# A change to a kernel

A Trainium2 kernel in raw Bass. Each change is traced through the code before it is run; then its result is given, and at the end why.

## The inputs

From the reference program:

~~~python
D_MODEL = 1024
BATCH = 1
SEQ = 256
DEPTH = 2
N_MIXERS = 2
N_HEADS = 8
HEAD_DIM = D_MODEL // N_HEADS
DIFF_HALF = HEAD_DIM // 2
MOBA_BLOCK = 256
MOBA_TOPK = 3
Q_BLOCK = 128
D_FF = -(-8 * D_MODEL // (3 * 256)) * 256
N_BUCKETS = 32
MAX_EXACT = N_BUCKETS // 2
MAX_DISTANCE = 2048
N_MOBA_LAYERS = (DEPTH + 1) // 2
N_DIFF_LAYERS = DEPTH // 2
RMS_EPS = 1e-6
NEG_INF = -1e30
DEPTH_2 = 1
N_MIXERS_2 = 3
CONF_CONV_WIDTH = 31
POOL_WINDOWS = (2, 4, 8, 16)
POOL_GROUPS = len(POOL_WINDOWS)
POOL_GROUP_DIM = D_MODEL // POOL_GROUPS
SHORT_CONV_WIDTH = 3
FFN_CONV_WIDTH = 3
D_FF_2 = 2816
LN_EPS = 1e-5
N_A = (DEPTH_2 + N_MIXERS_2 - 1) // N_MIXERS_2
N_B = (DEPTH_2 + N_MIXERS_2 - 2) // N_MIXERS_2
N_C = (DEPTH_2 + N_MIXERS_2 - 3) // N_MIXERS_2
_drawn_inputs = setup_inputs
def setup_inputs(seed=0):
    out = dict(first_inputs(seed))
    for name, value in second_inputs(seed + 1).items():
        if name != "x":
            out[name + "_2"] = value
    return out
def setup_inputs(seed=0):
    import zlib
    import numpy as np
    out = dict(_drawn_inputs(seed))
    spreads = {}
    factors = {'mod_b_2': 2.814,
     'norm_pre_mix_2': 5.671,
     'norm_post_mix_2': 6.04,
     'norm_pre_ffn_2': 4.676,
     'norm_post_ffn_2': 6.213,
     'a_pw1_b_2': 8.0,
     'a_dw_b_2': 7.641,
     'a_ln_g_2': 5.156,
     'a_ln_b_2': 8.0,
     'a_pw2_b_2': 8.0,
     'f_dw_b_2': 8.0}
    for name, (base, spread) in spreads.items():
        noise = np.random.default_rng([zlib.crc32(name.encode()), seed]).standard_normal(out[name].shape)
        drawn = base * np.exp(spread * noise) if base else spread * noise
        out[name] = __import__('jax').numpy.asarray(drawn.astype(out[name].dtype))
    for name, factor in factors.items():
        out[name] = (out[name] * factor).astype(out[name].dtype)
    return out
~~~

## The kernel

This version passes the check below. Parts that the changes do not touch are left out, as marked.

~~~python
from contextlib import ExitStack
import concourse.bass as bass
from concourse import mybir
F32 = mybir.dt.float32
F32R = mybir.dt.float32r
ALU = mybir.AluOpType
ACT = mybir.ActivationFunctionType
AX = mybir.AxisListType
P = 128
S = 256
D = 1024
H = 8
KT = D // P
TT = S // P
# ... lines 15 to 27 left out
MOD_STEP, MOD_WIDE = 24, 128
# ... lines 29 to 33 left out
USE = {0: (0, 0, 0, 0), 1: (4, 4, 4, 4), 2: (15, 15, 15, 4), 3: (19, 19, 19, 8),
       4: (30, 30, 30, 8), 5: (34, 34, 32, 10)}
ROWS = {0: 0, 1: 8, 2: 30, 3: 38, 5: 60}
STEPS = {1: 0, 3: 22, 4: 44, 5: 52}
HEADS = {0: 0, 2: 8}
GATE_BANK = {0: 1, 1: 0, 2: 2, 3: 0, 4: 0, 5: 0}
NI_A, NI_F, NI_C = H // 2, FT // 2, KT // 2
def build(nc, x, c, rel_bias, ada_w, ada_b, norm_g, moba_w_qkv, moba_w_o, diff_w_qkv, diff_w_o,
# ... lines 42 to 45 left out
    with ExitStack() as ctx:
# ... lines 47 to 61 left out
        xt_eps = sb("xt", [P, TT, D + 1])
        xs_pad = sb("xs", [P, TT, D + 1])
        h_hi = sb("h_hi", [P, KT, S], F32R)
        h_lo = sb("h_lo", [P, KT, S], F32R)
# ... lines 66 to 78 left out
        ssy = sb("ssy", [P, 2 * TT])
# ... lines 80 to 84 left out
        Y = ctx.enter_context(nc.psum_tensor("Y", [P, 4, 512], F32))
        work = ctx.enter_context(nc.psum_tensor("work", [P, 4, 512], F32))
        xt, xs = xt_eps[:, :, 0:D], xs_pad[:, :, 0:D]
        whi, wlo = ([half[:, u, :] for half in halves for u in range(4)] for halves in ((whi_a, whi_b), (wlo_a, wlo_b)))
        v_hi, v_lo = whi_b[:, 0:2, :], wlo_b[:, 0:2, :]
# ... lines 90 to 92 left out
        vv = mix[:, 512:1024].rearrange("p (t n) -> p t n", t=TT)
        pr = mix[:, 1024:1792].rearrange("p (c n) -> p c n", c=2)
        pT = mix[:, 1792:2176]
        oraw_eps = mix[:, 2176:2434].rearrange("p (t n) -> p t n", t=TT)
        osc_eps = mix[:, 2434:2692].rearrange("p (t n) -> p t n", t=TT)
# ... lines 98 to 119 left out
        for bank, g0, g1 in ((1, 1, 4), (2, 4, 6)):
# ... lines 121 to 147 left out
        hi = [sem(f"unit_hi{u}") for u in range(8)]
        lo = [sem(f"unit_lo{u}") for u in range(8)]
        used = [sem(f"unit_multiplied{u}") for u in range(8)]
# ... lines 151 to 174 left out
        q_ev, k_ev, s_mm, sb_done, mx_done = sem("q_ev"), sem("k_ev"), sem("s_mm"), sem("sb_done"), sem("mx_done")
        ng_done, ex_done, rc_done = sem("ng_done"), sem("ex_done"), sem("rc_done")
        p_done, pT_mm, pT_ev = sem("p_done"), sem("pT_mm"), sem("pT_ev")
        pv_mm, v_ev = sem("pv_mm"), sem("v_ev")
# ... lines 179 to 192 left out
        def need(eng, s, v):
            if not (isinstance(v, int) and v <= 0):
                eng.wait_ge(s, v)
        def sweep(eng, peel, n, s, body):
# ... lines 197 to 202 left out
            elif end > peel:
# ... lines 204 to 217 left out
        def _(sp):
            def load(u, n, src):
                need(sp, hi[u], n)
                need(sp, lo[u], n)
# ... lines 222 to 229 left out
            def unit(s, p, i, j):
# ... lines 231 to 233 left out
                elif s == 4:
# ... lines 235 to 237 left out
                load(2 * p + j, i + USE[s][p], src)
# ... lines 239 to 241 left out
            def ada_rows(layer, b2, q):
                need(sp, gemv, 48 * layer + b2 * 4 + (q - 3))
                sp.dma_start(ada_raw[:, q % 4, :],
                             ada[layer][q * P:(q + 1) * P, bass.ds(b2 * HALF, D)]).then_inc(ada_ld[q % 4], 16)
            def first_block(b):
                for q in range(KT):
                    if b and q == 0:
                        sp.wait_ge(first_mm, 1)
                    elif b:
# ... lines 251 to 264 left out
            for s in range(LAST + 1):
# ... lines 266 to 287 left out
                elif s == 4:
# ... lines 289 to 294 left out
                    pw2_pair(2, 2, USE[4][2] + 1)
                    pw2_pair(3, 3, USE[4][3] + 1)
# ... lines 297 to 299 left out
                else:
                    def ffn_loads(i, j, odd=None):
# ... lines 302 to 304 left out
                        elif isinstance(i, int) and i <= 2:
# ... lines 306 to 316 left out
                        elif more:
# ... lines 318 to 327 left out
                    if more:
# ... lines 329 to 331 left out
                        else:
                            pw2_pair(0, 2, USE[4][2])
                            pw2_pair(1, 3, USE[4][3])
                        for q in range(4, KT):
                            ada_rows(s // 2 + 1, 2 * (NBLK - 2), q)
            for t in range(TT):
                sp.wait_ge(x_ready, 2 * LAST + t + 1)
                sp.dma_start(out[0, t * P:(t + 1) * P, :], xt[:, t, :]).then_inc(stored, 16)
            sp.wait_ge(stored, 16 * TT)
        @block.gpsimd
        def _(pool):
# ... lines 343 to 350 left out
            def gains(layer):
                need(pool, x_ready, 4 * layer)
# ... lines 353 to 358 left out
            def rstd_y(s, t):
                c = slice(t, t + 1)
# ... lines 361 to 384 left out
            for s in range(LAST + 1):
                for t in range(TT):
# ... lines 387 to 393 left out
                elif s in (1, 3):
# ... lines 395 to 410 left out
                if s == 2:
                    def head_rstd(i):
                        for at in range(2 * TT):
                            t = at % TT
# ... lines 415 to 424 left out
                if s == 4:
# ... lines 426 to 437 left out
                    pool.tensor_tensor(ln_rs, ln_ms, mhalf.broadcast_to([P, TT]), ALU.pow).then_inc(lrs_done, 1)
                for t in range(TT):
                    rstd_y(s, t)
        @block.tensor
        def _(pe):
            def col_product(dst, u, n, early=None, before=None):
                pe.wait_ge(lo[u], n + 1)
                for k in range(KT):
                    if early is not None and (k % 2 == 0 or k == 1):
                        pe.wait_ge(hlo, h_parts_before(early) + (1, 2, 3, 0, 4, 0, 5)[k])
                    ws = slice(k * P, (k + 1) * P)
                    for m, (w, h) in enumerate(((whi, h_hi), (whi, h_lo), (wlo, h_hi))):
                        mm = pe.matmul(dst, w[u][:, ws], h[:, k, :], start=(k == 0 and m == 0),
                                       stop=(k == KT - 1 and m == 2))
                        if before is not None and k == 0 and m == 0:
                            mm.then_inc(before, 1)
                mm.then_inc(used[u], 1)
            def first_pair(s, units, banks, n):
                for u in units:
                    pe.wait_ge(lo[u], n + 1)
                for k in range(KT):
                    ws = slice(k * P, (k + 1) * P)
                    for c, (u, bank) in enumerate(zip(units, banks)):
                        if c == 0 and (k % 2 == 0 or k == 1):
                            pe.wait_ge(hlo, h_parts_before(s) + (1, 2, 3, 0, 4, 0, 5)[k])
                        elif k == 0:
                            pe.wait_ge(hlo, h_parts_before(s) + 2)
                        for m, (w, h) in enumerate(((whi, h_hi), (whi, h_lo), (wlo, h_hi))):
                            mm = pe.matmul(work[:, bank, 0:S], w[u][:, ws], h[:, k, :], start=(k == 0 and m == 0),
                                           stop=(k == KT - 1 and m == 2))
                        if k == KT - 1:
                            mm.then_inc(used[u], 1)
            def row_tile(a_h, a_l, u, n, t, first=False, end=False):
                pe.wait_ge(lo[u], n + 1)
                ts = slice(t * P, (t + 1) * P)
                parts = ((a_h, whi), (a_h, wlo), (a_l, whi))
                if end:
                    for f in range(2):
                        for m, (a, w) in enumerate(parts):
                            mm = pe.matmul(Y[:, 2 * t + f, :], a[:, ts], w[u][:, f * 512:(f + 1) * 512],
                                           start=False, stop=(m == 2))
                        mm.then_inc(*((used[u], 1) if t and f else (y_done, 1)))
                else:
                    for m, (a, w) in enumerate(parts):
                        for f in range(2):
                            mm = pe.matmul(Y[:, 2 * t + f, :], a[:, ts], w[u][:, f * 512:(f + 1) * 512],
                                           start=(first and m == 0), stop=False)
                    if t == TT - 1:
                        mm.then_inc(used[u], 1)
            def row_quarter(a_h, a_l, u, n, q, first=False):
                t, f = q // 2, q % 2
                pe.wait_ge(lo[u], n + 1)
                for m, (a, w) in enumerate(((a_h, whi), (a_h, wlo), (a_l, whi))):
                    mm = pe.matmul(Y[:, q, :], a[:, t * P:(t + 1) * P], w[u][:, f * 512:(f + 1) * 512],
                                   start=(first and m == 0), stop=False)
            def row_product(a_h, a_l, u, n, first=False, end=False, half_way=None):
                row_tile(a_h, a_l, u, n, 0, first, end)
                if half_way:
                    half_way()
                row_tile(a_h, a_l, u, n, 1, first, end)
            def mod_columns(s, layer, b0):
                for b in range(b0, b0 + 2):
                    pe.wait_ge(gemv, 8 * (NBLK * layer + b + 1))
                    for n in range(KT):
                        m, at = (b - b0) * KT + n, b * D + n * P
                        mm = pe.matmul(mod_bank[s][:, m * MOD_STEP:m * MOD_STEP + MOD_WIDE], acc[:, at:at + P],
                                       ones[:, 0:MOD_WIDE], start=True, stop=True)
                mm.then_inc(mod_cols, 1)
# ... lines 506 to 523 left out
            def pre_norm(s):
                if s % 2:
                    pe.wait_ge(mod_ga_used, s // 2 + 1)
                need(pe, x_ready, 2 * s)
                for t in range(TT):
                    pe.wait_ge(xs_ready, 2 * s + t + 1)
                    for k in range(KT):
# ... lines 531 to 533 left out
                        if t and s in BY_DIAGONAL:
                            mm = pe.matmul(to, xt[:, t, k * P:(k + 1) * P], xs[:, t, 0:P], start=True, stop=True)
                        else:
                            mm = pe.transpose(to, xs[:, t, k * P:(k + 1) * P], ident[:])
                        if t == TT - 1:
                            mm.then_inc(hT, 1)
            def first_columns(b):
                pe.wait_ge(first_ld(0), 16 * (b + 1))
                for n in range(KT):
                    mm = pe.matmul(mod_bank[0][:, b * KT + n:b * KT + n + 1], first_raw(0)[:, n * P:(n + 1) * P],
                                   csil[:, 0:1], start=False, stop=False)
                mm.then_inc(first_mm, 1)
            def first_sums(b):
                for n in range(KT):
                    if n == 0 and b:
                        pe.wait_ge(first_half, 1)
                    elif n == 0 or (b and n == KT // 2):
                        pe.wait_ge(gemv, 8 * (b + 1))
                    m, at = b * KT + n, b * D + n * P
                    mm = pe.matmul(mod_bank[0][:, m:m + 1], acc[:, at:at + P], ones[:, 0:1], start=False, stop=(m == 2 * KT - 1))
                if b:
                    mm.then_inc(mod_cols, 1)
            def par_columns(g):
                rows = PAR_ROWS[g]
                pe.transpose(par_bank[g], prow[0:rows, g, :], ident[0:rows, 0:rows]).then_inc(par_T, 1)
            pe.wait_ge(consts, 5)
            pe.wait_ge(c_loaded, 32)
            par_columns(0)
            pe.wait_ge(csil_ready, 1)
            pe.wait_ge(bias0_loaded, 16)
            pe.matmul(mod_bank[0][:, 0:2 * KT], bias0, ident[32:32 + 2 * KT, 32:32 + 2 * KT], start=True, stop=False)
            first_columns(0)
            pe.wait_ge(rel_loaded, 48)
            pe.matmul(Y[0:H, 0, 0:REL], relt[:], onehot, start=True, stop=True).then_inc(rel_mm, 1)
            pe.wait_ge(par_loaded, 16 * 16)
            for g in range(1, len(PAR_ROWS)):
                par_columns(g)
            pe.wait_ge(rel_row, 1)
            pe.wait_ge(cols_ready, 2)
            first_sums(0)
            first_columns(1)
            pre_norm(0)
            first_sums(1)
            def attention(s):
                hb, rb, nb, nb3 = HEADS[s], ROWS[s], USE[s][0], USE[s][3]
                def head_out_T(T, n):
                    pe.wait_ge(osn, (T - hb) * 2 + 2)
                    pe.wait_ge(v_ev, n)
                    for t in range(TT):
                        mm = pe.transpose(work[:, 1, S + t * P:S + (t + 1) * P], osc[:, t, :], ident[:])
                    mm.then_inc(oT_mm, 1)
                def probs_T(T, more=True):
                    pe.wait_ge(p_done, T * 2 + 2)
                    pe.wait_ge(q_ev, (T + 2 if more else T + 1))
                    for m in range(3):
                        mm = pe.transpose(work[:, 0, m * P:(m + 1) * P], pr[:, 0, m * P:(m + 1) * P], ident[:])
                    mm.then_inc(pT_mm, 1)
                def head_values(i, j):
                    pe.wait_ge(pT_ev, i * 2 + (hb + j + 1))
                    pe.wait_ge(v_ev, i + (hb // 2 + 1))
                    if s == 2:
                        need(pe, alo, i * 2 + (rb + j))
                    v0, v1 = (vv[:, t, j * P:(j + 1) * P] for t in range(TT))
                    if s == 0:
                        pe.matmul(work[:, 3, 0:P], v0, pT[:, 0:P], start=True, stop=True)
                        pe.matmul(work[:, 3, P:S], v0, pT[:, P:S], start=True, stop=False)
                        mm = pe.matmul(work[:, 3, P:S], v1, pT[:, S:3 * P], start=False, stop=True)
                    else:
                        pe.matmul(work[:, 1, 0:P], pT[:, 0:P], v0, start=True, stop=True)
                        pe.matmul(work[:, 1, P:S], pT[:, P:S], v0, start=True, stop=False)
                        mm = pe.matmul(work[:, 1, P:S], pT[:, S:3 * P], v1, start=False, stop=True)
                    mm.then_inc(pv_mm, 1)
                def scores(T):
                    pe.wait_ge(q_ev, T + 1)
                    pe.wait_ge(k_ev, T + 1)
                    if s == 0:
                        need(pe, sb_done, T)
                        pe.matmul(work[:, 2, 0:P], qk[:, 0:P], qk[:, S:S + P], start=True, stop=True)
                        mm = pe.matmul(work[:, 2, P:3 * P], qk[:, P:S], qk[:, S:2 * S], start=True, stop=True)
                    else:
                        need(pe, sb_done, (T - hb) * 2 + HEADS[2])
                        for g in range(2):
                            half = slice(g * 64, (g + 1) * 64)
                            pe.matmul(work[:, 2 + g, 0:P], qk[half, 0:P], qk[half, S:S + P],
                                      start=True, stop=True)
# ... lines 619 to 638 stand in the diff
                lag = 2 if s == 0 else 3
                def w_o_quarter(i, j, first):
                    pe.wait_ge(alo, i * 2 + (rb + j + 1))
                    row_quarter(a_hi[j], a_lo[j], 6 + j, i + nb3, 0, first)
                def w_o_rest(i, j, first):
                    row_quarter(a_hi[j], a_lo[j], 6 + j, i + nb3, 1, first)
                    row_tile(a_hi[j], a_lo[j], 6 + j, i + nb3, 1, first)
                def step(i, j):
                    n = i * 2 + j
                    T = n + hb
                    need(pe, pT_ev, T - 1)
                    if s and n == 0:
                        first_pair(s, (0, 2), (0, 1), nb)
                    else:
                        col_product(work[:, 0, 0:S], j, i + nb, s if n == 0 else None, used[4] if j else None)
                        if s == 0:
                            need(pe, alo, T - 1)
                        else:
                            need(pe, sb_done, n * 2 + HEADS[2])
                        col_product(work[:, 3, 0:S], 2 + j, i + nb)
                    if n >= lag:
                        w_o_quarter((n - lag) // 2, (n - lag) % 2, n == lag)
                    if s == 2 and n > 1:
# ... lines 662 to 674 stand in the diff
                T = hb + H
                if s == 0:
                    probs_T(T - 1, more=False)
                    pe.wait_ge(sb_done, H)
                    pe.wait_ge(v_ev, NI_A)
                    mod_gate_a(0)
                    head_values(NI_A - 1, 1)
                    w_o(NI_A - 1, 0)
                else:
                    w_o(NI_A - 2, 1)
                    head_out_T(T - 2, T // 2)
                    probs_T(T - 1, more=False)
                    pe.wait_ge(sb_done, 2 * H + HEADS[2])
                    pe.wait_ge(gemv, 8 * (NBLK + 3))
                    mod_gate_half(2 * D, GATE_BANK[2], 0)
                    head_values(NI_A - 1, 1)
                    w_o(NI_A - 1, 0)
                    head_out_T(T - 1, T // 2)
                    mod_gate_half(2 * D, GATE_BANK[2], 1).then_inc(mod_ga, 1)
                w_o(NI_A - 1, 1, end=True)
                pe.wait_ge(pT_ev, T)
                mod_next(s // 2)
            def gated(s):
                rb, fb, nb, nb2 = ROWS[s], STEPS[s], USE[s][0], USE[s][2]
                def down(i, j, first=False):
                    pe.wait_ge(alo, i * 2 + (rb + j + 1))
                    row_product(a_hi[j], a_lo[j], 4 + j, i + nb2, first)
                def last_down(j, t):
                    pe.wait_ge(alo, rb + FT - 1 + j)
                    row_tile(a_hi[j], a_lo[j], 4 + j, NI_F - 1 + nb2, t, end=bool(j))
                def products(i, j):
                    start = isinstance(i, int) and i == 0
                    before = i * 2 + j - 1
                    if start and j == 0:
                        first_pair(s, (0, 2), (0, 1), nb)
                        return
                    if not start:
                        if s == 5:
                            pe.wait_ge(cv_g, before)
                        else:
                            pe.wait_ge(gate_done, before + fb)
                    col_product(work[:, 2 * j, 0:S], j, i + nb)
                    if not start:
                        if s == 5:
                            pe.wait_ge(cv_u, before)
                        else:
                            pe.wait_ge(act_done, before + fb)
                    col_product(work[:, 2 * j + 1, 0:S], 2 + j, i + nb)
                products(0, 0)
                products(0, 1)
                down(0, 0, first=True)
                with pe.Fori(1, NI_F - 1) as i:
                    products(i, 0)
                    down(i - 1, 1)
                    products(i, 1)
                    down(i, 0)
                products(NI_F - 1, 0)
                down(NI_F - 2, 1)
                products(NI_F - 1, 1)
                last_down(0, 0)
                pe.wait_ge(act_done, fb + FT - 1)
                mod_gate_f(s // 2)
# ... lines 737 to 741 left out
            def conformer():
                nb, fb = USE[4][0], STEPS[4]
                def conv(i, j, half_way=None):
                    T = i * 2 + j
                    pe.wait_ge(ulo, T + 1)
                    need(pe, conv_done, T - 1)
                    for m in range(NP):
                        pe.wait_ge(diag_done, T * NP + (m + 1))
                        for n, (w, u) in enumerate(((0, u_hi), (0, u_lo), (1, u_hi))):
                            mm = pe.matmul(Y[:, j, 0:S], diag[w][:, m, :], u[j][:, m:m + S],
                                           start=(m == 0 and n == 0), stop=(m == NP - 1 and n == 2))
                        mm.then_inc(diag_used, 1)
                        if half_way and m == NP // 2:
                            half_way()
                def mean_sum(k):
# ... lines 757 to 760 left out
                    mm = pe.matmul(Y[:, 2, 0:S], ones[:], convT[:, k, :], start=(k in (0, 2)), stop=(k in (1, KT - 1)))
                    if k == 1:
                        mm.then_inc(shift_mm, 1)
                    if k == KT - 1:
                        mm.then_inc(mean_mm, 1)
                def token_sums(block, column, first=False, end=False):
                    for t in range(TT):
                        mm = pe.matmul(work[:, 2 + t, column:column + 1], block[:, t * P:(t + 1) * P], per_channel,
                                       start=first, stop=end)
                    return mm
                def step(i, j):
# ... lines 772 to 784 left out
                    elif not start:
# ... lines 786 to 805 left out
                for n, ks in enumerate(ln_squares):
# ... lines 807 to 813 left out
                    for m, k in enumerate(ks):
                        token_sums(ln_squares[ks][:, m * S:(m + 1) * S], 0, first=(k == 0))
# ... lines 816 to 819 left out
                for t in range(TT):
                    mm = pe.matmul(work[:, 3, t * P:(t + 1) * P], ln_rs[:, t:t + 1].broadcast_to([P, P]), ident[:],
                                   start=True, stop=True)
                mm.then_inc(lrs_mm, 1)
                b2_bank(1)
                for ks, tiles in (((0,), (0, 1)), ((1,), (0, 1)), ((2,), (0, 1)), ((3,), (0, 1)),
                                  ((4, 5, 6, 7), (0,)), ((4, 5, 6, 7), (1,))):
                    for t in tiles:
                        for k in ks:
                            r, j = k // 2, k % 2
                            pe.wait_ge(p_lo, k + 1 if r == 0 else r + 2)
                            row_tile(h_hi[:, k, :], h_lo[:, k, :], 4 + 2 * (r % 2) + j,
                                     USE[4][2 + r % 2] + r // 2, t, end=(k == KT - 1))
# ... lines 833 to 836 left out
            for s in range(LAST + 1):
# ... lines 838 to 844 left out
                elif s == 4:
# ... lines 846 to 849 left out
        def _(act):
            def prep(u, n):
                act.wait_ge(ld[u], n * 16 + 16)
                need(act, used[u], n)
                act.activation(whi[u], raw[:, u, :], ACT.Copy).then_inc(hi[u], 1)
            def pre_stats(s):
                if s == 0:
                    act.wait_ge(consts, 5)
                for t in range(TT):
# ... lines 859 to 870 left out
            for t in range(TT):
# ... lines 872 to 892 left out
            for t in range(TT):
# ... lines 894 to 906 left out
            def pre_norm(s):
# ... lines 908 to 917 left out
                def high(k0, k1, by_v, by_a):
                    need(act, h32v, h_parts_before(s) + by_v)
                    need(act, h32a, 3 * s + by_a)
                    act.activation(h_hi[:, k0:k1, :], x_parts(s, k0, k1), ACT.Copy).then_inc(hhi, 1)
# ... lines 922 to 931 left out
            def post_norm(s, u, n):
                for t in range(TT):
                    for f in range(2):
# ... lines 935 to 937 left out
                        else:
                            act.wait_ge(used[u], n + 1)
                        act.activation(xs[:, t, f * 512:(f + 1) * 512], Y[:, b, :], ACT.Square, scale=D ** -0.5,
                                       accum_out=ssy[:, b:b + 1]).then_inc(ssy_done, 1)
            def attention(s):
                hb, rb, nb, nb3 = HEADS[s], ROWS[s], USE[s][0], USE[s][3]
                ne = 2 if s == 0 else 4
                def probs_T(T):
                    act.wait_ge(pT_mm, T + 1)
                    need(act, pv_mm, T)
                    act.activation(pT, work[:, 0, 0:3 * P], ACT.Copy).then_inc(pT_ev, 1)
                def out_hi(i, j):
                    if s == 0:
                        act.wait_ge(pv_mm, i * 2 + (hb + j + 1))
# ... lines 952 to 955 left out
                    need(act, used[6 + j], i + nb3)
                    act.activation(a_hi[j], src, ACT.Copy, scale=by).then_inc(ahi, 1)
                def squares(T):
                    act.wait_ge(ocp, T - hb + 1)
                    act.wait_ge(eps_column, 1)
                    for t in range(TT):
                        need(act, oT_mm, T - hb)
                        act.activation(osc_eps[:, t, :], oraw_eps[:, t, :], ACT.Square,
                                       scale=0.125, accum_out=sso[:, t:t + 1]).then_inc(oss, 1)
                def step(i, j):
                    n = i * 2 + j
                    T = n + hb
                    last = n == H - 1
                    act.wait_ge(used[j], i + (nb + 1))
                    need(act, s_mm, T)
                    act.activation(qk[:, 0:S], work[:, 0, 0:S], ACT.Copy).then_inc(q_ev, 1)
                    if s == 0 or n:
                        act.wait_ge(used[2 + j], i + (nb + 1))
# ... lines 974 to 978 left out
                    first = s == 0 and n == 0
                    if first:
                        act.wait_ge(lam_seq, 2)
                        act.activation(lame, lamv, ACT.Exp).then_inc(lam_exp, 1)
                    elif not last:
# ... lines 984 to 990 left out
                    for q, (a, b) in enumerate(((0, P), (P, 3 * P))):
# ... lines 992 to 997 left out
                    elif n:
                        prep(7 - j, (n - 1) // 2 + nb3)
                    if j == 0:
                        act.wait_ge(used[5], i + (nb + 1))
                        need(act, pv_mm, T)
                        act.activation(mix[:, 512:1024], work[:, 1, :], ACT.Copy).then_inc(v_ev, 1)
                    if first:
# ... lines 1005 to 1014 left out
                T = hb + H
# ... lines 1016 to 1022 left out
            def gated(s):
                rb, fb, nb, nb2 = ROWS[s], STEPS[s], USE[s][0], USE[s][2]
                gate = gate_of[s]
                def step(i, j, more):
# ... lines 1027 to 1030 left out
                    act.wait_ge(used[j], i + (nb + 1))
# ... lines 1032 to 1050 left out
                    need(act, used[4 + j], i + nb2)
# ... lines 1052 to 1058 left out
            def conformer():
                nb, fb = USE[4][0], STEPS[4]
                gate = gate_of[4]
                for j in range(2):
                    act.wait_ge(used[6 + j], USE[4][3])
                def step(i, j, more):
# ... lines 1065 to 1081 left out
                    act.wait_ge(used[2 + j], i + (nb + 1))
# ... lines 1083 to 1094 left out
                    need(act, diag_used, T * NP - NP)
# ... lines 1096 to 1114 left out
                for j in range(2):
                    prep(6 + j, USE[4][3])
                for n, ks in enumerate(((0,), (1,), (2, 3), (4, 5), (6, 7))):
# ... lines 1118 to 1123 left out
                    hs = slice(ks[0], ks[-1] + 1)
                    act.activation(h_hi[:, hs, :], convT[:, hs, :], ACT.Copy).then_inc(p_hi, 1)
                prep(1, NI_C + nb)
                prep(3, NI_C + nb)
                for p in (2, 3):
                    for j in range(2):
                        prep(2 * p + j, USE[4][p] + 1)
            for s in range(LAST + 1):
# ... lines 1132 to 1135 left out
                if s in (1, 3):
                    prep(1, USE[s][0])
                    prep(3, USE[s][1])
                    prep(5, USE[s][2])
                else:
                    for j in range(2):
                        prep(4 + j, USE[s][2])
# ... lines 1143 to 1146 left out
                if s in (0, 2):
                    attention(s)
                    post_norm(s, 7, USE[s][3] + NI_A - 1)
                elif s == 4:
                    conformer()
                    post_norm(s, 7, USE[4][3] + 1)
                else:
                    gated(s)
                    post_norm(s, 5, USE[s][2] + NI_F - 1)
        @block.vector
        def _(dve):
            def prep(u, n):
                dve.wait_ge(hi[u], n + 1)
                dve.tensor_tensor(wlo[u], raw[:, u, :], whi[u].bitcast(F32),
                                  ALU.subtract).then_inc(lo[u], 1)
# ... lines 1162 to 1192 left out
            def pre_norm(s):
                if s:
                    for t in range(TT):
# ... lines 1196 to 1208 left out
                def low(k0, k1, n):
                    dve.wait_ge(hhi, h_parts_before(s) + n)
                    dve.tensor_tensor(h_lo[:, k0:k1, :], x_parts(s, k0, k1), h_hi[:, k0:k1, :].bitcast(F32),
# ... lines 1212 to 1241 left out
            def post_norm(s):
# ... lines 1243 to 1246 left out
                for t in range(TT):
                    for f in range(2):
                        b, fs = 2 * t + f, slice(f * 512, (f + 1) * 512)
# ... lines 1250 to 1259 left out
            def attention(s):
                hb, rb, nb, nb3 = HEADS[s], ROWS[s], USE[s][0], USE[s][3]
# ... lines 1262 to 1270 left out
                def copy_out(T):
                    dve.wait_ge(pv_mm, T + 1)
                    dve.tensor_copy(oraw, work[:, 1, 0:S].rearrange("p (t n) -> p t n", t=TT)).then_inc(ocp, 1)
                def norm_out(T):
                    for t in range(TT):
                        dve.wait_ge(ors, (T - hb) * 2 + (t + 1))
                        dve.wait_ge(ocp, T - hb + 1)
                        dve.tensor_scalar(osc[:, t, :], oraw[:, t, :],
                                          rso[:, t:t + 1], None, ALU.mult).then_inc(osn, 1)
                def softmax(T, h, biased, between):
                    ng = 1 if s == 0 else 2
                    n1 = (T - hb) * ng + (0 if s == 0 else HEADS[2])
                    dve.wait_ge(s_mm, T + 1)
                    need(dve, pT_mm, T)
# ... lines 1285 to 1291 left out
                    for q, (a, b) in enumerate(((0, P), (P, 3 * P))):
# ... lines 1293 to 1295 left out
                    dve.tensor_scalar(mneg[:, 0:2 * ng], mmax[:, 0:2 * ng], -1.0, None,
                                      ALU.mult).then_inc(ng_done, 1)
                    between()
                    n2 = (T - hb) * (2 * ng) + (0 if s == 0 else 2 * HEADS[2])
                    dve.wait_ge(ex_done, n2 + 2 * ng)
                    dve.reciprocal(mrec[:, 0:2 * ng], msum[:, 0:2 * ng]).then_inc(rc_done, 1)
                    dve.wait_ge(rc_done, T + 1)
                    if s == 0:
                        for q, (a, b) in enumerate(((0, P), (P, 3 * P))):
                            dve.tensor_scalar(pr[:, 0, a:b], pr[:, 0, a:b], mrec[:, q:q + 1], None,
                                              ALU.mult).then_inc(p_done, 1)
                        return
                    n3 = (T - hb) * 3
                    dve.tensor_scalar(lrec, mrec.rearrange("p (q g) -> p q g", g=2)[:, :, 1], lamf[:, 0:1], None,
                                      ALU.mult).then_inc(dif_seq, 1)
                    dve.wait_ge(dif_seq, n3 + 1)
                    for q, (a, b) in enumerate(((0, P), (P, 3 * P))):
                        dve.tensor_scalar(pr[:, 1, a:b], pr[:, 1, a:b], lrec[:, q:q + 1], None,
                                          ALU.mult).then_inc(dif_seq, 1)
                    for q, (a, b) in enumerate(((0, P), (P, 3 * P))):
                        dve.wait_ge(dif_seq, n3 + 2 + q)
                        dve.scalar_tensor_tensor(pr[:, 0, a:b], pr[:, 0, a:b], mrec[:, 2 * q:2 * q + 1],
                                                 pr[:, 1, a:b], ALU.mult, ALU.subtract).then_inc(p_done, 1)
                def first_attention_step(i, j):
                    n = i * 2 + j
                    last = n == H - 1
                    def sums(m0, m1):
                        for m in range(m0, m1):
                            gemv_step(0, (FIRST + m // KT) * 2, m % KT)
                    def between():
                        if n:
                            out_lo((n - 1) // 2, 1 - j)
                        if n and not last:
                            prep(j, i + (nb + 1))
                            prep(2 + j, i + (nb + 1))
                    m0, m1 = HEAD_LOADS[n], HEAD_LOADS[n + 1]
                    ahead = m0 + (m1 - m0) // 2 if 1 < n and not last else m0
                    sums(m0, ahead)
                    softmax(n + hb, n, None, between)
                    if n == 0:
                        prep(0, nb + 1)
                        prep(2, nb + 1)
                    if last:
                        sums(m0, m0 + 1)
                    prep(6 + j, i + nb3)
                    if not last:
                        sums(ahead, m1)
                        prep(4 + j, i + (nb + 1))
                def second_attention_step(i, j):
                    n = i * 2 + j
                    T = n + hb
                    last = n == H - 1
                    def between():
                        if not last:
                            if n == 2:
                                prep(6, nb3)
                            prep(j, i + (nb + 1))
                            if n != 1:
                                prep(2 + j, i + (nb + 1))
                        if n:
                            norm_out(T - 1)
                    if n == 0:
                        need(dve, s_mm, T)
                        dve.wait_ge(used[2], nb + 1)
                        dve.tensor_copy(qk[:, S:2 * S], work[:, 1, 0:S]).then_inc(k_ev, 1)
                        prep(3, USE[2][1])
                    if n > 2:
                        out_lo(i - 1, j)
                    if n == 2:
                        copy_out(T - 1)
                    softmax(T, n, (lambda: copy_out(T - 1)) if n and n != 2 else None, between)
                    if n == 1:
                        prep(2 + j, i + (nb + 1))
                        out_lo(0, 0)
                        prep(4 + j, i + (nb + 1))
                        return
                    if n:
                        prep(7 - j, (n - 1) // 2 + nb3)
                    if last:
                        return
                    for q in {0: (4,), 4: (5,), 6: (6, 7)}.get(n, ()):
                        gemv_step(1, 2 * (NBLK - 2), q)
                    prep(4 + j, i + (nb + 1))
                for i in range(NI_A):
                    for j in range(2):
                        if s == 0:
                            first_attention_step(i, j)
                        else:
                            second_attention_step(i, j)
                T = hb + H
                if s == 0:
                    gemv_step(0, 2 * 4, 6)
                    out_lo(NI_A - 1, 1)
                    gate_a(0)
                    gemv_step(0, 2 * 4, 7)
                else:
                    out_lo(NI_A - 1, 0)
                    copy_out(T - 1)
                    prep(7, NI_A - 1 + nb3)
                    norm_out(T - 1)
                    out_lo(NI_A - 1, 1)
                    gate_a(2)
            def lam_and_gain():
                dve.wait_ge(lam_loaded, 16)
                lam = lam_in.rearrange("p (a b n) -> p a b n", a=2, b=2)
                dve.tensor_tensor(lam_pr.rearrange("p (a n) -> p a n", a=2), lam[:, :, 0, :], lam[:, :, 1, :],
                                  ALU.mult).then_inc(lam_seq, 1)
                dve.wait_ge(lam_seq, 1)
                dve.tensor_reduce(lamv, lam_pr.rearrange("p (a n) -> p a n", a=2), AX.X, ALU.add).then_inc(lam_seq, 1)
                dve.wait_ge(lam_exp, 1)
                dve.tensor_tensor(lamf[:, 1:2], lame[:, 0:1], lame[:, 1:2], ALU.subtract).then_inc(lam_seq, 1)
                dve.wait_ge(lam_seq, 3)
                dve.tensor_scalar(lamf[:, 0:1], lamf[:, 1:2], LAMBDA_INIT, None, ALU.add).then_inc(lam_seq, 1)
                dve.tensor_scalar(subg, cols[:, SUB:SUB + 1], (1.0 - LAMBDA_INIT) * 2 ** 0.5, None, ALU.mult).then_inc(lam_seq, 1)
                dve.wait_ge(lam_seq, 5)
            def gated(s):
                rb, fb, nb, nb2 = ROWS[s], STEPS[s], USE[s][0], USE[s][2]
                gate = gate_of[s]
                fdw = cols[:, FDW:FDW + 8 * FT].rearrange("p (a g t) -> p a g t", a=4, g=2)
                def step(i, j, more, odd):
                    start = isinstance(i, int) and i == 0
                    t1 = i * 2 + (j + 1)
                    F = i * 2 + (fb + j)
                    def sums(q):
                        if s == 5:
                            if isinstance(i, int) and 1 <= i <= 4 and q == 0:
                                gemv_step(2, 2 * NBLK - 2, 2 * (i - 1) + j)
                        elif isinstance(i, int) and i < 2:
                            gemv_step(s // 2, 2 * NBLK - 2, 4 * i + 2 * j + q)
# ... lines 1425 to 1441 left out
                    if s == 5:
# ... lines 1443 to 1455 left out
                        dve.wait_ge(used[2 + j], i + (nb + 1))
# ... lines 1457 to 1469 left out
                    else:
# ... lines 1471 to 1474 left out
                        dve.wait_ge(used[2 + j], i + (nb + 1))
# ... lines 1476 to 1509 left out
            def conformer():
                nb, fb = USE[4][0], STEPS[4]
# ... lines 1512 to 1520 left out
                def step(i, j, more):
# ... lines 1522 to 1543 left out
                    for c, m in enumerate(range(NP, CONV)):
# ... lines 1545 to 1550 left out
                        elif c == 1 and T > 3:
                            dve.wait_ge(shift_done, 1)
                            v = dve.scalar_tensor_tensor(sums, u[:, m:m + S], w, shift, ALU.mult, ALU.subtract)
                        elif c == 1:
# ... lines 1555 to 1561 left out
                    elif not j and not start:
# ... lines 1563 to 1574 left out
                    pair = convT[:, 2 * r:2 * r + 2, :]
                    dve.scalar_tensor_tensor(pair, Y[:, 2, 0:S].unsqueeze(1).broadcast_to([P, 2, S]), -1.0 / D, pair,
                                             ALU.mult, ALU.add).then_inc(d_done, 1)
                pair = ln_squares[(4, 5)]
                dve.wait_ge(sq_done, 4)
                dve.tensor_tensor(pair[:, 0:S], pair[:, 0:S], pair[:, S:2 * S], ALU.add).then_inc(fold_done, 1)
                dve.wait_ge(mean_mm, 1)
                dve.tensor_scalar(shift, Y[:, 2, 0:S], 1.0 / P, None, ALU.mult).then_inc(delta_done, 1)
                dve.wait_ge(sq_done, len(ln_squares))
                centred(0)
                dve.wait_ge(var_mm, 1)
                dve.tensor_copy(ln_mean, work[:, 2:4, 1]).then_inc(lmean_done, 1)
                dve.wait_ge(lmean_done, 1)
                dve.tensor_tensor(ln_mean2, work[:, 2:4, 1], ln_mean, ALU.mult).then_inc(lmean_done, 1)
                dve.wait_ge(lmean_done, 2)
                dve.scalar_tensor_tensor(ln_ms, work[:, 2:4, 0], LN_EPS, ln_mean2, ALU.add,
                                         ALU.subtract).then_inc(lms_done, 1)
                centred(1)
                centred(2)
                groups = ((0,), (1,), (2, 3), (4, 5), (6, 7))
                def scale_group(n):
                    hs = slice(groups[n][0], groups[n][-1] + 1)
                    rows = len(groups[n])
                    dve.wait_ge(d_done, groups[n][-1] // 2 + 1)
                    dve.tensor_tensor(convT[:, hs, :], convT[:, hs, :],
                                      work[:, 3, 0:S].unsqueeze(1).broadcast_to([P, rows, S]),
                                      ALU.mult).then_inc(z_done, 1)
                def low_group(n):
                    hs = slice(groups[n][0], groups[n][-1] + 1)
                    dve.wait_ge(p_hi, n + 1)
                    dve.tensor_tensor(h_lo[:, hs, :], convT[:, hs, :], h_hi[:, hs, :].bitcast(F32),
                                      ALU.subtract).then_inc(p_lo, 1)
                dve.wait_ge(lrs_mm, 1)
                scale_group(0)
                scale_group(1)
                centred(3)
                low_group(0)
                scale_group(2)
                scale_group(3)
                low_group(1)
                scale_group(4)
                prep(6, USE[4][3])
                low_group(2)
                prep(7, USE[4][3])
                low_group(3)
                low_group(4)
                prep(1, NI_C + nb)
                prep(3, NI_C + nb)
                gate_a(4)
                for p in (2, 3):
                    for j in range(2):
                        prep(2 * p + j, USE[4][p] + 1)
                for q in range(4, KT):
                    gemv_step(2, 2 * (NBLK - 2), q)
            for s in range(LAST + 1):
                pre_norm(s)
                if s == 0:
                    for u in (2, 1, 3):
                        prep(u, 0)
                if s in (1, 3):
                    prep(1, USE[s][0])
                    prep(3, USE[s][1])
                    prep(5, USE[s][2])
                else:
                    for j in range(2):
                        prep(4 + j, USE[s][2])
                    if s == 4:
                        prep(3, USE[s][1])
                if s == 3:
                    dve.wait_ge(thi, 1)
                    adw = cols[:, ADW:ADW + CONV * KT].rearrange("p (c t) -> p t c", t=KT)
                    dve.tensor_tensor(tap_lo, adw, tap_hi, ALU.subtract).then_inc(tlo, 1)
                if s in (0, 2):
                    if s == 0:
                        lam_and_gain()
                        dve.wait_ge(bias_loaded, 32)
                        gemv_start(2)
                    attention(s)
                    post_norm(s)
                elif s == 4:
                    conformer()
                    post_norm(s)
                else:
                    gated(s)
                    post_norm(s)
def relative_constants():
    import math
    import numpy as np
    buckets, exact, far = 32, 16, 2048
    rel = np.arange(REL) - (REL - S)
    n = np.maximum(rel, 0)
    nf = np.maximum(n, 1).astype(np.float32)
    large = exact + (np.log(nf / np.float32(exact)) / np.float32(math.log(far / exact))
                     * np.float32(buckets - exact)).astype(np.int32)
    bucket = np.where(n < exact, n, np.minimum(large, buckets - 1))
    onehot = ((np.arange(buckets)[:, None] == bucket[None, :]) & (rel >= 0)).astype(np.float32)
    fill = np.broadcast_to(np.where(rel >= 0, 0.0, -1e30).astype(np.float32), (H, REL))
    return np.ascontiguousarray(onehot), np.ascontiguousarray(fill)
_INS = ["x", "c", "rel_bias", "ada_w", "ada_b", "norm_g", "moba_w_qkv", "moba_w_o", "diff_w_qkv",
        "diff_w_o", "diff_lambda", "diff_subln_g", "ffn_w_in", "ffn_w_out", "c_2", "mod_w_2", "mod_b_2",
        "norm_pre_mix_2", "norm_post_mix_2", "norm_pre_ffn_2", "norm_post_ffn_2", "a_pw1_w_2",
        "a_pw1_b_2", "a_dw_w_2", "a_dw_b_2", "a_ln_g_2", "a_ln_b_2", "a_pw2_w_2", "a_pw2_b_2",
        "f_up_w_2", "f_dw_w_2", "f_dw_b_2", "f_down_w_2"]
def kernel(**inputs):
    import numpy as np
    import concourse.bacc as bacc
    from concourse.bass_utils import run_bass_kernel_spmd
    nc = bacc.Bacc("TRN2", target_bir_lowering=False, num_devices=1)
    arrays, args = {}, []
    given = {name: np.ascontiguousarray(inputs[name]) for name in _INS}
    given["bucket_onehot"], given["causal_fill"] = relative_constants()
    for name, a in given.items():
        arrays[f"in_{name}"] = a
        args.append(nc.dram_tensor(f"in_{name}", a.shape, mybir.dt.from_np(a.dtype), kind="ExternalInput").ap())
    out = nc.dram_tensor("out", (1, S, D), F32, kind="ExternalOutput").ap()
    build(nc, *args, out)
    r = run_bass_kernel_spmd(nc, [arrays], core_ids=[0])
    return r.results[0]["out"]
~~~

## The check

Each version is built for the chip and then run in the instruction-level simulator with its race detector on. The run must end, and the outputs must be finite and agree with the reference within bounds. A version can fail by a data race, a semaphore race, a deadlock, NaN or inf, wrong values, a read of memory that it has not written, or a refusal by the build. The simulator fills memory that was never written with NaN and refuses most reads of bytes that still belong to an earlier tile.

## Change 1, to the kernel above

~~~diff
--- before.py
+++ after.py
@@ -619,20 +619,36 @@
                             mm = pe.matmul(work[:, 2 + g, P:3 * P], qk[half, P:S], qk[half, S:2 * S],
                                            start=True, stop=True)
                     mm.then_inc(s_mm, 1)
-                def values(T, n):
-                    pe.wait_ge(lo[4], n + 1)
-                    pe.wait_ge(lo[5], n + 1)
+                value_tiles = (0, 1) if s == 0 else (1, 0)
+                value_parts = ((h_hi, v_hi), (h_lo, v_hi), (h_hi, v_lo))
+                def value_product(t, k, m):
+                    h, w = value_parts[m]
+                    return pe.matmul(work[:, 1, t * S:(t + 1) * S], h[:, k, t * P:(t + 1) * P],
+                                     w[:, :, k * P:(k + 1) * P], start=(k == 0 and m == 0), stop=(k == KT - 1 and m == 2))
+                def value_tile(t):
+                    for k in range(KT):
+                        for m in range(3):
+                            mm = value_product(t, k, m)
+                    return mm
+                def first_values(n):
+                    for u in (4, 5):
+                        pe.wait_ge(hi[u], n + 1)
+                    for k in range(KT):
+                        for m in range(2):
+                            value_product(value_tiles[0], k, m)
+                    for u in (4, 5):
+                        pe.wait_ge(lo[u], n + 1)
+                    for k in range(KT):
+                        value_product(value_tiles[0], k, 2)
+                def values(T, n, first):
+                    if not first:
+                        pe.wait_ge(lo[4], n + 1)
+                        pe.wait_ge(lo[5], n + 1)
+                        need(pe, v_ev, n - nb + hb // 2)
+                        value_tile(value_tiles[0])
                     if s == 2:
                         need(pe, ocp, T - hb)
-                    need(pe, v_ev, n - nb + hb // 2)
-                    for t in range(TT):
-                        ts = slice(t * P, (t + 1) * P)
-                        for k in range(KT):
-                            ws = slice(k * P, (k + 1) * P)
-                            for m, (h, w) in enumerate(((h_hi, v_hi), (h_lo, v_hi), (h_hi, v_lo))):
-                                mm = pe.matmul(work[:, 1, t * S:(t + 1) * S], h[:, k, ts], w[:, :, ws],
-                                               start=(k == 0 and m == 0), stop=(k == KT - 1 and m == 2))
-                    mm.then_inc(used[5], 1)
+                    value_tile(value_tiles[1]).then_inc(used[5], 1)
                 def w_o(i, j, first=False, end=False, half_way=None):
                     pe.wait_ge(alo, i * 2 + (rb + j + 1))
                     row_product(a_hi[j], a_lo[j], 6 + j, i + nb3, first, end, half_way)
@@ -662,13 +678,15 @@
                         head_out_T(T - 2, i + (hb // 2 + j))
                     if n:
                         probs_T(T - 1)
+                    else:
+                        first_values(nb)
                     scores(T)
                     if n:
                         head_values((n - 1) // 2, 1 - j)
                     if n >= lag:
                         w_o_rest((n - lag) // 2, (n - lag) % 2, n == lag)
                     if j == 0:
-                        values(T, i + nb)
+                        values(T, i + nb, n == 0)
                 for i in range(NI_A):
                     step(i, 0)
                     step(i, 1)
~~~

### Trace

1. Hunks in order.
 - Hunk 1 replaces `values(T, n)` with `value_product`, `value_tile`, `first_values(n)` and `values(T, n, first)`. These touch `work` bank 1 (columns 0:256 for tile 0, 256:512 for tile 1), `v_hi`/`v_lo`, `h_hi`/`h_lo`, and the semaphores `hi[4]`, `hi[5]`, `lo[4]`, `lo[5]`, `v_ev`, `ocp`, `used[5]`. Tile order is (0, 1) for s = 0 and (1, 0) for s = 2.
 - In the same hunk, for s = 2, `need(pe, ocp, T - hb)` moves behind the first value tile.
 - Hunk 2 calls `first_values(nb)` before `scores(T)` when n = 0, and passes `n == 0` to `values`.

2. Operands of `value_product`. Before, a [P, 256] output took `h_hi[:, k, ts]` and `v_hi[:, :, ws]`. Now the output is `work[:, 1, t*S:(t+1)*S]`, the stationary operand `h[:, k, t*P:(t+1)*P]` and the moving operand `w[:, :, k*P:(k+1)*P]`, with the same shapes (128x128 and 128x2x128). The output is 256 fp32 values, 1 KiB, inside one 2 KiB bank. Legal.

3. Does splitting m = 0, 1 from m = 2 break accumulation? `first_values` gives `start` at k = 0, m = 0. The 15 other products of the first pass and the 8 of m = 2 have start False, and `stop` falls on k = 7, m = 2. Only `lo` waits lie between the passes, with no other matmul into bank 1. The second tile's `start` then clears the whole bank's bits, but the first tile is finished and its data stays. All 24 terms are summed, for either tile order.

4. Are the weights ready? ACT's `prep(4 + j, USE[s][2])` raises `hi[u]` after writing `whi[u]`. `v_hi = whi_b[:, 0:2, :]` is units 4 and 5. For s = 0, nb = 0 and USE[0][2] = 0; for s = 2, both are 15. The `hi` wait at n + 1 therefore names the right load, and `lo` at n + 1 comes before m = 2 reads `v_lo`. DVE's `prep` reads `whi` at the same time as PE, two reads in SBUF.
 `h_hi` and `h_lo` are covered by the `hlo` waits over all k in `col_product(..., early)` or `first_pair`, both earlier on PE. Closed.

5. Can the next load overwrite the value weights early? `used[5]` still fires on the last product of the second tile. `used[4]` fires through `before` on the first product of the odd step's query, which PE issues after `values`. The Trainium skill's TensorE page says matmuls start and complete in program order, so the increment follows all value products. Closed.

6. Deadlock? Both ACT and DVE call `prep(4 + j, USE[s][2])` ahead of `attention(s)`, and these do not depend on `scores`. At s = 2, n = 0, DVE waits on `used[2]`, which `first_pair` raises before `first_values`. Nothing in the new waits depends on a later PE instruction. Closed.

7. Bank 1 at s = 0. Keys use `work[:, 3, 0:S]`, queries bank 0, and outputs bank 3; bank 1 carries values. ACT reads it with `mix[:, 512:1024], work[:, 1, :]` after `used[5]`. Trips n = 2, 4, 6 wait `v_ev` for 1, 2, 3 before the first tile, as needed. Start-up users of a bank 1 are built in omitted lines (`for bank, g0, g1 in ((1, 1, 4), ...)`), so they are not judged.

8. Bank 1 at s = 2, n = 0. `first_pair(s, (0, 2), (0, 1), nb)` puts the query in `work[:, 0, 0:S]` and the key in `work[:, 1, 0:S]`. On completion of the key, `used[2]` is raised and DVE runs `dve.tensor_copy(qk[:, S:2 * S], work[:, 1, 0:S]).then_inc(k_ev, 1)`. PE's next work is now `first_values(15)`, whose first output is `work[:, 1, S:2S]`.
 Is there an order between that write and the DVE read? `first_values` waits only `hi[4]`, `hi[5]` >= 16, then `lo[4]`, `lo[5]` >= 16. DVE issues those `lo` increments in `prep(4 + j, USE[s][2])`, before `attention`, hence before the key copy. None proves the copy has run. The wait that did, `pe.wait_ge(k_ev, T + 1)` (9 here), sits in `scores`, now after `first_values`; formerly all value products came behind it.
 No bytes overlap: the read is columns 0:256 and the write 256:512. That explains the order (1, 0). The bank is the same, however, on all 128 partitions.

9. Do disjoint columns of one bank suffice? The Trainium skill's PSUM page says a TensorE write and a VectorE access to one bank and quadrant at once raise `PSUM_COLLISION` even at disjoint columns, with no arbitration, and that ordering must be by bank and quadrant. The unchanged kernel keeps to this: `need(pe, alo, i * 2 + (rb + j))` holds `head_values`, which writes columns 0:256, until the previous head's output, transposed into columns 256:512, has been consumed. Step 8 is therefore an unordered pair on one bank. DVE starts on `used[2]`, precisely when PE goes on to the value products, so a real overlap is likely when `hi` is already up.

10. Later trips at s = 2. At n = 2, `head_values(0, 1)` writes `work[:, 1, 0:S]` and raises `pv_mm`; DVE's `copy_out(T - 1)` reads it and raises `ocp`. PE then runs `w_o_rest` only if n >= 3, so not here. `values(T, 16, False)` waits `lo` and `v_ev`, then writes columns 256:512 with `value_tile(1)`. Only afterwards comes `need(pe, ocp, 2)`.
 Do those waits imply `copy_out`? `v_ev` >= 5 marks the previous values' evacuation. The `lo[4]` increment comes from `prep(4 + j, i + (nb + 1))` at DVE n = 1, before the copy for head 1. So the DVE read and the PE write of bank 1 are again unordered. At n = 4 and 6 the same movement applies. The second tile, columns 0:256, does wait for `ocp`, so its bytes are safe.

11. Values themselves. In the simulator, with no byte overlap at any of these places, no stale read, NaN or wrong sum follows from the ordering. The fault is in bank access between engines.

12. Weighing. Accumulation, weight readiness, reuse and deadlock close. Two unordered same-bank pairs remain, both at s = 2: the key copy against `first_values` at n = 0, met first, then `copy_out` against the first value tile at n = 2, 4, 6. The missing orders are `k_ev` and `ocp`. The remaining doubt is whether the detector works by bank or by byte. The forecast is a PSUM bank conflict between TensorE's value write and VectorE's key copy.

Verdict before the run: it fails with a data race (chance of passing: 23 in 100).

### Result

The version failed with a data race.

~~~text
PsumBankConflict: PSUM bank conflict (core 0): DVE READ(work) and the earlier PE WRITE(work) both use PSUM bank 5, partitions 0-31, and nothing orders them: the earlier instruction is PE instruction #2244 and engine DVE is only synchronized with PE instructions through #2228.
Prior Instruction I-2957 :  PE Matmult out=[dt.float32@work_set+768:[[2048, 128], [1, 256]]] in=[dt.float32r@whi_b_set+896:[[4096, 128], [1024, 2], [1, 128]], dt.float32r@h_lo_set+1920:[[2048, 128], [1, 128]]] start_tensor_calc=False stop_tensor_calc=False tile_size=(128, 128) tile_position=(0, 0) 
Current Instruction I-8112 : DVE TensorCopy wait:S[unit_multiplied2]>=16 out=[dt.float32@mix_set+256:[[2692, 128], [1, 256]]] in=[dt.float32@work_set+512:[[2048, 128], [1, 256]]]  update:S[k_ev]++1
  Fil
~~~

## Trying a fix

Steps 8 and 10. PE #2244, `work_set+768`, is the last of the 16 `v_hi` products; DVE's `k_ev` copy reads `work_set+512`, ordered only through #2228. At `s == 2`, `first_values` needs `k_ev`, and later first tiles need `ocp`, before writing that bank.

~~~diff
--- before.py
+++ after.py
@@ -632,4 +632,6 @@
                     return mm
                 def first_values(n):
+                    if s == 2:
+                        pe.wait_ge(k_ev, hb + 1)
                     for u in (4, 5):
                         pe.wait_ge(hi[u], n + 1)
@@ -642,4 +644,6 @@
                         value_product(value_tiles[0], k, 2)
                 def values(T, n, first):
+                    if s == 2:
+                        need(pe, ocp, T - hb)
                     if not first:
                         pe.wait_ge(lo[4], n + 1)
@@ -647,6 +651,4 @@
                         need(pe, v_ev, n - nb + hb // 2)
                         value_tile(value_tiles[0])
-                    if s == 2:
-                        need(pe, ocp, T - hb)
                     value_tile(value_tiles[1]).then_inc(used[5], 1)
                 def w_o(i, j, first=False, end=False, half_way=None):
~~~

`k_ev` at 9 follows the key copy, which needs only `used[2]` from `first_pair` and the 8 earlier `s_mm` increments, so PE can wait without a cycle. `ocp` returns to its passing place, ahead of both value tiles, after `head_values`. The early `v_hi` products still precede `scores`. The remaining risk is another bank 1 reader in a left-out line, now met earlier; at `s == 0` the run raised nothing before this message. Chance of passing: 92 in 100.

The patched version passed the check.

The run confirms that the patch as a whole passes the check (not run on a chip). It cures the fault: `k_ev` orders the key copy before the first products, and `ocp` guards both tiles again. It gives up overlap at s = 2: the first products with the key copy, and later first tiles with `copy_out`. The move of the `ocp` wait was not tested alone, so its need rests on the code.

## Why change 1 failed

The deciding rule is that no two engines may access one PSUM bank and quadrant at the same time, disjoint columns included. The check applies it to accesses that nothing orders, and the Trainium skill's PSUM page states it for the chip: `PSUM_COLLISION`, with colliding readers mostly getting wrong data. On a chip the key copy could therefore return wrong data whenever the two overlap. Before the change, `scores` and the `ocp` wait both stood ahead of every value product in their trips.

The trace in hindsight. The forecast was right. Step 8 decided it, and step 9 supplied the bank rule. Step 10 has a slip: "The `lo[4]` increment comes from `prep(4 + j, i + (nb + 1))` at DVE n = 1". There j = 1, so that call preps unit 5; the `lo[4]` increment to 17 comes from n = 0. Both precede the copy for head 1, so the conclusion stands. The result settles step 12's doubt: for two different engines in PSUM, the detector works by bank and quadrant, not by byte. Step 10's pair was not reported by the failing run, and the patched version orders it by `ocp`. Step 9's account of what consumes the transposed output rests on left-out lines. Step 7 left the start-up use of bank 1 unjudged; the patched version keeps the early products at s = 0 and passed.

To carry over. When a PSUM access is moved ahead of a wait, list every other engine's access to the same bank and quadrant that this wait ordered, and see that something still orders each of them. Disjoint columns of the bank do not.
